# A change to a kernel

A Trainium2 kernel in Tile for eight cores. Each change is traced through the code before it is run; then its result is given, and at the end why.

## The inputs

From the reference program:

~~~python
D_MODEL = 1024
BATCH = 1
SEQ = 512
DEPTH = 2
CHUNK = 64
RMS_EPS = 1e-6
S5_WIDTH = 512
S5_GROUP_CH = 16
S5_GROUPS = S5_WIDTH // S5_GROUP_CH
S5_STATE = 64
ML_HEADS = 4
ML_HEAD_DIM = 128
ML_WIDTH = ML_HEADS * ML_HEAD_DIM
ML_CONV = 4
AB_IN = S5_WIDTH + 3 * ML_WIDTH
AB_OUT = S5_WIDTH + ML_WIDTH
SWA_Q_HEADS = 16
SWA_KV_HEADS = 2
SWA_GROUP = SWA_Q_HEADS // SWA_KV_HEADS
SWA_HEAD_DIM = 64
SWA_WINDOW = 128
SWA_WIN_CHUNKS = SWA_WINDOW // CHUNK
SWA_QKV = (SWA_Q_HEADS + 2 * SWA_KV_HEADS) * SWA_HEAD_DIM
N_REL_BUCKETS = 32
REL_MAX_DIST = 128
D_FF = 2816
FFN_CONV = 3
N_EVEN = (DEPTH + 1) // 2
N_ODD = DEPTH // 2
kernel_name = 'hybrid_s5_mlstm_swa_convffn'
~~~

The reference program's inputs, by name, type and shape, before any split over the cores:

~~~text
x: bfloat16 [1, 512, 1024]
rel_bias: bfloat16 [32, 16]
norm_mix_g: bfloat16 [2, 1024]
norm_ffn_g: bfloat16 [2, 1024]
norm_final_g: bfloat16 [1024]
ffn_w_up: bfloat16 [2, 1024, 5632]
ffn_conv_w: bfloat16 [2, 3, 2816]
ffn_conv_b: bfloat16 [2, 2816]
ffn_w_down: bfloat16 [2, 2816, 1024]
ab_w_in: bfloat16 [1, 1024, 2048]
s5_log_dt: bfloat16 [1, 32]
s5_a_re: bfloat16 [1, 32, 64]
s5_a_im: bfloat16 [1, 32, 64]
s5_b_re: bfloat16 [1, 32, 64, 16]
s5_b_im: bfloat16 [1, 32, 64, 16]
s5_c_re: bfloat16 [1, 32, 16, 64]
s5_c_im: bfloat16 [1, 32, 16, 64]
s5_d: bfloat16 [1, 512]
s5_w_glu: bfloat16 [1, 512, 512]
ml_conv_w: bfloat16 [1, 4, 512]
ml_conv_b: bfloat16 [1, 512]
ml_w_q: bfloat16 [1, 4, 128, 128]
ml_w_k: bfloat16 [1, 4, 128, 128]
ml_w_gates: bfloat16 [1, 1536, 8]
ml_b_gates: bfloat16 [1, 8]
ml_norm_g: bfloat16 [1, 512]
ab_w_out: bfloat16 [1, 1024, 1024]
swa_w_qkv: bfloat16 [1, 1024, 1280]
swa_b_qkv: bfloat16 [1, 1280]
swa_sinks: bfloat16 [1, 16]
swa_w_o: bfloat16 [1, 1024, 1024]
~~~

## The kernel

This version passes the check below. Parts that the changes do not touch are left out, as marked.

~~~python
# ... lines 1 to 4 stand in the diff
BF = mybir.dt.bfloat16
HF = mybir.dt.float16
F32 = mybir.dt.float32
I32 = mybir.dt.int32
ACT = mybir.ActivationFunctionType
OP = mybir.AluOpType
AX = mybir.AxisListType
ALL = ("core_a", "core_b", "hbm")
# ... lines 13 to 39 left out
NTAU = 9
NREV = 8
NJ = 65
NN = NTAU + NREV + NJ
def _bucket(rel):
    nb, max_exact = 16, 8
    n = np.abs(rel)
    scaled = np.log(np.maximum(n, 1) / max_exact) / np.log(128 / max_exact) * (nb - max_exact)
# ... lines 48 to 76 stand in the diff
    with (
# ... lines 78 to 81 left out
    ):
        def psum():
            return PS.tile([128, 512], F32, name="ps", tag="ps")
        def psumb(dt=BF):
            return PS.tile([128, 1024], dt, name="psb", tag="ps")
# ... lines 87 to 90 left out
        def prep(shape):
            return WK.tile(shape, F32, name="prep", tag="prep", bufs=4)
# ... lines 93 to 158 stand in the diff
        SP.dma_start(out=WKk[:], in_=ins["ml_w_k"][0, 0])
        wg8 = W.tile([128, 3, 8], BF, name="wg8")
        wg = ins["ml_w_gates"]
# ... lines 162 to 203 stand in the diff
        qib = [[W.tile([128, 8, 256], HF, name=f"QI{i}{h}") for h in range(2)] for i in range(2)]
        XN = [xnb[i % 2] for i in range(NX)]
# ... lines 206 to 208 left out
        GR = [W.tile([16, 256], F32, name=f"GR{h}") for h in range(2)]
        G2 = [W.tile([64, 256], HF, name=f"G2{h}") for h in range(2)]
# ... lines 211 to 228 stand in the diff
        V.memset(onesD[:], 1.0 / 1024)
# ... lines 230 to 233 left out
        hT = [W.tile([128, 8, 32], F32, name=f"hT{h}") for h in range(2)]
        pt = psumb()
        for d in range(8):
            T.transpose(pt[:, d * 64:(d + 1) * 64], xo[:, d * 128:(d + 1) * 128], idb[0:64, 0:64])
# ... lines 238 to 247 stand in the diff
        n_sems = 2 * (2 * NX + 3)
        with tc.collective(replica_groups=GROUPS, shared_outs=shared, sems=n_sems) as cc:
            free = list(cc.sems)
            def exchange(dst, src, dsta, **kw):
                s = free.pop(0)
                inc = cc.remote_dma_broadcast_einops(dst, src, remote_sem=s, **kw)
                cc.wait_inc(s, inc, acquire=[dsta])
            def rsqrt(y, src, eps, n):
# ... lines 256 to 259 left out
                for _ in range(2):
                    V.tensor_tensor(u[:], y, y, op=OP.mult)
                    V.tensor_tensor(u[:], u[:], xh[:], op=OP.mult)
                    V.scalar_tensor_tensor(y, u[:], 1.5, y, op0=OP.subtract, op1=OP.mult)
            def norm_scale(h, gcol, dst):
# ... lines 265 to 271 stand in the diff
                rs = WK.tile([128, 1, 32], F32, name="rs")
                rsqrt(rs[:, 0, :], p[:, 0:32], 1e-6, 32)
                V.tensor_tensor(dst, hg, rs[:].broadcast_to([128, 8, 32]), op=OP.mult)
# ... lines 275 to 286 left out
            def send_partials(i, h, lhs, rhs, nk):
                po = PO[i][h]
                for d2 in range(4):
                    p = psum()
                    for e in range(2):
                        d = 2 * d2 + e
                        for k in range(nk):
                            mm(p[:, e * 256:(e + 1) * 256], lhs(k, d), rhs(k), k == 0, k == nk - 1)
                    src = p[:].rearrange("p (d s t) -> p d s t", d=2, s=8)
                    dst = po[:, :, 2 * d2:2 * d2 + 2, :].rearrange("p s d t -> p d s t")
                    if d2 % 2 == 0:
                        A.copy(dst, src)
                    else:
                        V.tensor_copy(dst, src)
                exchange(QI[i][h][:], po[:].rearrange("p s d t -> p s (d t)"), QI[i][h][:], rearrange="R p S f -> S p R f")
# ... lines 302 to 305 left out
            are = W.tile([128, 4], F32, name="are")
            V.tensor_scalar(are[:], p[:, 0:4], -1e-4, None, op0=OP.min)
            aim = W.tile([128, 4], F32, name="aim")
            V.tensor_copy(aim[:], p[:, 4:8])
            dtt = W.tile([128, 4], F32, name="dtt")
            A.activation(dtt[:], ldt[:], ACT.Exp)
# ... lines 312 to 341 stand in the diff
            t2 = W.tile([128, 4], F32, name="t2")
            rden = W.tile([128, 4], F32, name="rden")
# ... lines 344 to 349 stand in the diff
            V.tensor_tensor(t1[:], nr[:], are[:], op=OP.mult)
            V.tensor_tensor(t2[:], ms[:, :, 1], aim[:], op=OP.mult)
            V.tensor_tensor(t1[:], t1[:], t2[:], op=OP.add)
            V.tensor_tensor(qr[:], t1[:], rden[:], op=OP.mult)
            V.tensor_tensor(t1[:], ms[:, :, 1], are[:], op=OP.mult)
# ... lines 355 to 360 stand in the diff
                return t[:].unsqueeze(2).broadcast_to([128, 4, 16])
            Bc = W.tile([128, 4, 16], F32, name="Bc")
            Bs = W.tile([128, 4, 16], F32, name="Bs")
# ... lines 364 to 366 left out
            V.tensor_tensor(Bc[:], Bc[:], tb[:], op=OP.add)
            V.tensor_tensor(Bs[:], sbB[:], bc16(qr), op=OP.mult)
# ... lines 369 to 379 stand in the diff
                return t[:].unsqueeze(2).broadcast_to([128, 4, n, 16])
# ... lines 381 to 387 stand in the diff
            SM = W.tile([128, 4, 4, 128], BF, name="SM")
# ... lines 389 to 399 stand in the diff
            Cc = W.tile([128, 4, 16], F32, name="Cc")
            Cs = W.tile([128, 4, 16], F32, name="Cs")
# ... lines 402 to 404 left out
            V.tensor_scalar(Cs[:].rearrange("p g c -> p (g c)"), p[:, 64:128], -1.0, None, op0=OP.mult)
            RR = W.tile([128, 4, 9, 16], BF, name="RR")
            RM = W.tile([128, 4, 9, 16], BF, name="RM")
# ... lines 408 to 420 stand in the diff
                mm(pk[:, :, g, :], Bpad[:, g, 64:192], RR[:, g, 1:8:2, :], True, False)
                mm(pk[:, :, g, :], Bpad[:, g, 0:128], RR[:, g, 0:8:2, :], False, True)
# ... lines 423 to 445 stand in the diff
            QT = W.tile([128, 512], HF, name="QT")
            VN = W.tile([128, 4, 128], HF, name="VN")
            OG = W.tile([128, 512], HF, name="OG")
            YY = W.tile([128, 512], HF, name="YY")
            Fb = W.tile([128, 512], F32, name="Fb")
            Mb = W.tile([128, 512], F32, name="Mb")
# ... lines 452 to 457 left out
            def s1(h):
                hs = 256 * h
                pu = psum()
                for d in range(8):
                    mm(pu[:, 0:256].rearrange("p (r t) -> p r t", r=8), WIN[:, d, 0:128], xk(0, h, d), d == 0, d == 7)
                pus = pu[0:64, 0:256].rearrange("p (j s) -> p s j", s=8)
# ... lines 464 to 470 stand in the diff
                A.copy(XMB[:, 3 + hs:3 + hs + 256], px[:, 0:256])
                pv = psum()
# ... lines 473 to 475 left out
                A.copy(vT[:], pv[:, 0:256])
                pc = psum()
# ... lines 478 to 486 stand in the diff
                mm(pq[:, 0:256], WQ[:], xc[:], True, True)
                mm(pq[:, 256:512], WKk[:], xc[:], True, True)
                A.activation(QT[:, hs:hs + 256], pq[:, 0:256], ACT.Copy, scale=0.5)
# ... lines 490 to 500 left out
            def s2(h):
                j0 = 32 * h
                ps = psum()
                for w_, base in ((SL, 0), (SM, 128)):
                    for g in range(4):
                        for i in range(4):
# ... lines 507 to 513 stand in the diff
                for g in range(4):
# ... lines 515 to 521 stand in the diff
                for g in range(4):
                    o = pi[0:32, g * 128:(g + 1) * 128].rearrange("p (t c) -> p t c", t=8)
                    mm(o, zc[:, g, :], RR[:, g, 1:9, :], True, False)
# ... lines 525 to 528 left out
                for n, tau in enumerate((1, 3, 5, 7)):
                    mm(py[0:64, (tau - 1) * 32:256], KP[:, n, :], U2[h][:, 0:(9 - tau) * 32], n == 0, False)
                for t in range(8):
# ... lines 532 to 541 stand in the diff
                hs = 256 * h
                pg = psum()
                mm(pg[:, 256:512], selF, GR[h][:], True, True)
# ... lines 545 to 551 left out
                V.scalar_tensor_tensor(ls[:], f, 0.0, ab[:], op0=OP.min, op1=OP.subtract)
                V.tensor_tensor_scan(Fb[:, hs:hs + 256], onef[:], ls[:], 0.0 if h == 0 else Fb[:, 255:256], op0=OP.mult, op1=OP.add)
                a = tmpf()
# ... lines 555 to 561 stand in the diff
                V.tensor_copy(acol[:, 2 * h:2 * h + 2], pa[:, 0:2])
                pe = psum()
# ... lines 564 to 569 left out
                for t in range(nt):
                    c0 = 128 if t == 2 * h + 1 else 0
                    diag = t >= 2 * h
                    pS = psum()
                    mm(pS[:, c0:256], KT[:, t * 128:(t + 1) * 128], QT[:, hs + c0:hs + 256], True, True)
                    D = tmpf()
                    V.tensor_scalar(D[:, c0:256], Mb[:, hs + c0:hs + 256], acol[:, t:t + 1], 0.0, op0=OP.subtract, op1=OP.max)
# ... lines 577 to 583 stand in the diff
                    for e in range(c0 // 128, 2):
                        mm(pd[:, e:e + 1], Wm[:, e * 128:(e + 1) * 128], ones[:, 0:1], t == 0 and e == 0, t == nt - 1)
                sq = tmpb(BF)
# ... lines 587 to 595 left out
                cf = WK.tile([128, 2], F32, name="cf")
                rsqrt(cf[:], dd[:], 0.0, 2)
# ... lines 598 to 604 stand in the diff
            def s4(h):
                hs = 256 * h
                pz = psum()
# ... lines 608 to 622 stand in the diff
            s4(1)
            _tap(tc, "YY", YY[:])
# ... lines 625 to 637 stand in the diff
                G.memset(GB[0][m][:, 0:2], 0.0)
            def ffn(l, h):
                hs = 256 * h
                xi = 1 + 2 * l
                vs, acts = [], []
# ... lines 643 to 648 left out
                for m in range(3):
# ... lines 650 to 655 left out
                    vs.append(v)
                for m in range(3):
                    n = 128 if m < 2 else 96
# ... lines 659 to 669 stand in the diff
                kn = (128, 128, 96)
                send_partials(xi, h, lambda k, d: WDN[l][0:kn[k], k, d * 128:(d + 1) * 128], lambda k: acts[k][0:kn[k], :], 3)
# ... lines 672 to 679 left out
            HK = W.tile([128, 128], BF, name="HK")
            for e in range(2):
                src = fd[e:e + 1, 0:128]
# ... lines 683 to 689 stand in the diff
            G.tensor_copy(B0[:], B1[:, 0, :])
            G.memset(B0[:, 0:64], -1e30)
            snf = W.tile([128, 1], F32, name="snf")
            G.tensor_copy(snf[:], snk[:])
            AK = W.tile([128, 576], HF, name="AK")
            G.memset(AK[:, 0:64], 0.0)
            AQ = W.tile([128, 512], HF, name="AQ")
            AV = W.tile([128, 8, 64], HF, name="AV")
            AVT = W.tile([64, 576], HF, name="AVT")
            G.memset(AVT[:, 0:64], 0.0)
            def attn(h):
                hs = 256 * h
# ... lines 702 to 716 stand in the diff
                V.tensor_copy(AV[:, 4 * h:4 * h + 4, :], pw[:, 0:256].rearrange("p (c v) -> p c v", c=4))
                pS = psum()
# ... lines 719 to 754 left out
            def final(h):
                xf = WK.tile([128, 8, 32], BF, name="xf")
                norm_scale(h, 32, xf[:])
# ... lines 758 to 764 stand in the diff
                    eng = SP if q % 2 == 0 else A
                    eng.dma_start(out=out[0, 256 * h:256 * h + 256, 256 * q:256 * q + 256].rearrange("(r t) f -> t r f", r=8),
                                  in_=FR[h][32 * q:32 * q + 32, :, :])
# ... lines 768 to 773 stand in the diff
# ... lines 774 to 788 left out
~~~

## The check

Each version is built for the chip and then run in the instruction-level simulator with its race detector on. The run must end, and the outputs must be finite and agree with the reference within bounds. A version can fail by a data race, a semaphore race, a deadlock, NaN or inf, wrong values, a read of memory that it has not written, or a refusal by the build. The simulator fills memory that was never written with NaN and refuses most reads of bytes that still belong to an earlier tile. Tile gives a tile its slot at its first write; tiles of one tag take their slots in the order in which the code first writes them, while other ready work may be reordered; a deadlock over slots is found when the kernel is built. The race detector takes semaphore waits and drains, with what follows from them, as order. Queue order serves between TensorE's matmuls and transposes, except in the row-tile case below; on another engine it does not order a compute instruction's write after an earlier compute instruction's read, whatever the distance. It also counts as data races, when nothing orders them, two engines on one PSUM bank and 32-partition quadrant, reads included; two matmuls from different row tiles of one tiling mode into one bank and quadrant; and two Pool instructions in which different Q7 cores both read or both write the same 16 partitions, the cores being counted from each operand's start partition. A wait on an engine's compute instruction covers its earlier compute instructions. Most reads of SBUF or PSUM bytes last written under another tensor's name are refused, padding included.

## Change 1, to the kernel above

~~~diff
--- before.py
+++ after.py
@@ -1,4 +1,5 @@
 import math
+import ml_dtypes
 import numpy as np
 import concourse.bass as bass
 from concourse import mybir
@@ -48,29 +49,35 @@
     large = np.minimum(max_exact + scaled.astype(np.int32), nb - 1)
     return (rel > 0).astype(np.int32) * nb + np.where(n < max_exact, n, large)
 def _constants():
-    c = np.zeros((128, 5 * 128 + NN + 2), np.float32)
     p = np.arange(128)
+    c = np.zeros((128, 384), np.float32)
     c[:, 0:128] = np.eye(128)
     c[:, 128:256] = (p[None, :] >= p[:, None])
-    c[:16, 256:384] = ((p[:16] % 4) == 0)[:, None]
-    c[:16, 384:512] = ((p[:16] % 4) == 1)[:, None]
-    c[:, 512:640] = ((p[:, None] // 64 == p[None, :] // 64) & (p[:, None] % 64 == 63 - p[None, :] % 64))
+    c[:, 256:384] = ((p[:, None] // 64 == p[None, :] // 64) & (p[:, None] % 64 == 63 - p[None, :] % 64))
     n = np.concatenate([np.arange(9), np.arange(7, -1, -1), 8 * np.arange(65)])
-    c[:, 640:640 + NN] = n[None]
-    c[:64, 640 + NN] = -1.0
-    c[64:, 640 + NN] = 1.0
-    c[:64, 641 + NN] = 0.25
-    c[64:, 641 + NN] = 0.5
+    f = np.zeros((128, NN + 2), np.float32)
+    f[:, 0:NN] = n[None]
+    f[:64, NN] = -1.0
+    f[64:, NN] = 1.0
+    f[:, NN + 1] = 1e-6
+    sel = np.zeros((16, 272), np.float32)
+    for s in range(8):
+        for a in range(2):
+            sel[a * 4 + s // 2, 256 + 2 * s + a] = 0.25
+    sel[:, 0:128] = ((p[:16] % 4) == 0)[:, None]
+    sel[:, 128:256] = ((p[:16] % 4) == 1)[:, None]
     hot = np.zeros((32, 192), np.float32)
     rel = np.arange(191) - 127
     hot[_bucket(rel), np.arange(191)] = 1.0
-    return c, hot
+    return c.astype(ml_dtypes.bfloat16), f, sel, hot
 def kernel(tc, ins, outs):
     nc = tc.nc
     out = outs[0]
     V, A, T, G, SP = nc.vector, nc.scalar, nc.tensor, nc.gpsimd, nc.sync
-    cn, hn = _constants()
+    cn, fn, sn, hn = _constants()
     c_dram = nc.inline_tensor(cn, name="kconst")
+    f_dram = nc.inline_tensor(fn, name="kfloat")
+    s_dram = nc.inline_tensor(sn, name="ksel")
     h_dram = nc.inline_tensor(hn, name="khot")
     pid = SP.partition_id()
     pid = SP.snap(pid, min_val=0, max_val=7)
@@ -93,66 +100,48 @@
         def mm(o, l, r, start, stop):
             T.matmul(o, l, r, start=start, stop=stop)
         xo = W.tile([64, 1024], BF, name="xo")
-        xv = ins["x"]
-        for h in range(2):
-            SP.dma_start(out=xo[32 * h:32 * h + 32, :], in_=xv[0, bass.ds(pid * 32 + 256 * h, 32), :])
-        cst = W.tile([128, 642 + NN], F32, name="cst")
+        xv = ins["x"][0].rearrange("(h t) d -> h t d", h=2)
+        SP.dma_start(out=xo[:], in_=xv[:, bass.ds(pid * 32, 32), :])
+        cst = W.tile([128, 384], BF, name="cst")
         A.dma_start(out=cst[:], in_=c_dram[:, :])
-        rows = W.tile([80, 128], BF, name="rows")
-        V.memset(rows[:], 0.0)
+        rows = W.tile([40, 128], BF, name="rows")
         A.dma_start(out=rows[0:16, :], in_=ins["norm_mix_g"][:, :].rearrange("l (d p) -> (l d) p", p=128))
         A.dma_start(out=rows[16:32, :], in_=ins["norm_ffn_g"][:, :].rearrange("l (d p) -> (l d) p", p=128))
         A.dma_start(out=rows[32:40, :], in_=ins["norm_final_g"][:].rearrange("(d p) -> d p", p=128))
-        WIN = W.tile([128, 8, 384], BF, name="WIN")
-        wi = ins["ab_w_in"][0].rearrange("(d p) c -> p d c", p=128)
-        hd = pid // 2
-        hf = pid % 2
-        SP.dma_start(out=WIN[:, :, 0:64], in_=wi[:, :, bass.ds(pid * 64, 64)])
-        SP.dma_start(out=WIN[:, :, 128:256], in_=wi[:, :, bass.ds(hd * 128 + 512, 128)])
-        SP.dma_start(out=WIN[:, :, 64:128], in_=wi[:, :, bass.ds(pid * 64 + 1536, 64)])
-        SP.dma_start(out=WIN[:, :, 320:384], in_=wi[:, :, bass.ds(pid * 64 + 1024, 64)])
-        SP.dma_start(out=WIN[:, :, 256:320], in_=wi[:, :, bass.ds(hd * 128 - hf * 64 + 1088, 64)])
+        cf32 = W.tile([128, NN + 2], F32, name="cf32")
+        A.dma_start(out=cf32[:], in_=f_dram[:, :])
+        def rep2(ap):
+            return bass.AP(ap.tensor, ap.offset, [[64, 4], [0, 2], [1, 64]])
         r2 = W.tile([8, 128], BF, name="r2")
-        for e in range(2):
-            A.dma_start(out=r2[0:4, 64 * e:64 * e + 64], in_=ins["s5_a_re"][0])
-            A.dma_start(out=r2[4:8, 64 * e:64 * e + 64], in_=ins["s5_a_im"][0])
+        A.dma_start(out=r2[0:4, :].rearrange("g (e s) -> g e s", e=2), in_=rep2(ins["s5_a_re"][0]))
+        A.dma_start(out=r2[4:8, :].rearrange("g (e s) -> g e s", e=2), in_=rep2(ins["s5_a_im"][0]))
         ldt = W.tile([128, 4], BF, name="ldt")
         A.dma_start(out=ldt[:], in_=ins["s5_log_dt"][0:1, :].broadcast_to([128, 4]))
         bA = W.tile([128, 4, 16], BF, name="bA")
         bB = W.tile([128, 4, 16], BF, name="bB")
         bre = ins["s5_b_re"][0].rearrange("g p c -> p g c")
         bim = ins["s5_b_im"][0].rearrange("g p c -> p g c")
-        SP.dma_start(out=bA[0:64], in_=bre)
-        SP.dma_start(out=bA[64:128], in_=bim)
-        SP.dma_start(out=bB[0:64], in_=bim)
-        SP.dma_start(out=bB[64:128], in_=bre)
+        A.dma_start(out=bA[0:64], in_=bre)
+        A.dma_start(out=bA[64:128], in_=bim)
+        WIN = W.tile([128, 8, 384], BF, name="WIN")
+        wi = ins["ab_w_in"][0].rearrange("(d p) c -> p d c", p=128)
+        hd = pid // 2
+        hf = pid % 2
+        SP.dma_start(out=WIN[:, :, 128:256], in_=wi[:, :, bass.ds(hd * 128 + 512, 128)])
+        rows2 = W.tile([7, 128], BF, name="rows2")
+        V.memset(rows2[:], 0.0)
+        SP.dma_start(out=rows2[0:4, :], in_=ins["ml_conv_w"][0])
+        SP.dma_start(out=rows2[4:5, :], in_=ins["ml_conv_b"][:, :])
+        SP.dma_start(out=rows2[5:6, 64:128], in_=ins["ml_norm_g"][:, :])
+        SP.dma_start(out=rows2[6:7, 64:128], in_=ins["s5_d"][:, :])
+        SP.dma_start(out=WIN[:, :, 0:64], in_=wi[:, :, bass.ds(pid * 64, 64)])
+        SP.dma_start(out=WIN[:, :, 64:128], in_=wi[:, :, bass.ds(pid * 64 + 1536, 64)])
+        SP.dma_start(out=WIN[:, :, 320:384], in_=wi[:, :, bass.ds(pid * 64 + 1024, 64)])
+        SP.dma_start(out=WIN[:, :, 256:320], in_=wi[:, :, bass.ds(hd * 128 - hf * 64 + 1088, 64)])
         cA = W.tile([64, 128], BF, name="cA")
         cB = W.tile([64, 128], BF, name="cB")
-        cre = ins["s5_c_re"][0].rearrange("g c p -> (g c) p")
-        cim = ins["s5_c_im"][0].rearrange("g c p -> (g c) p")
-        SP.dma_start(out=cA[:, 0:64], in_=cre)
-        SP.dma_start(out=cA[:, 64:128], in_=cim)
-        SP.dma_start(out=cB[:, 0:64], in_=cim)
-        SP.dma_start(out=cB[:, 64:128], in_=cre)
-        SP.dma_start(out=rows[64:68, :], in_=ins["ml_conv_w"][0])
-        SP.dma_start(out=rows[68:69, :], in_=ins["ml_conv_b"][:, :])
-        SP.dma_start(out=rows[69:70, 64:128], in_=ins["ml_norm_g"][:, :])
-        SP.dma_start(out=rows[72:73, 64:128], in_=ins["s5_d"][:, :])
-        fcw = ins["ffn_conv_w"]
-        fcb = ins["ffn_conv_b"]
-        for l in range(2):
-            for m in range(3):
-                n = 128 if m < 2 else 96
-                SP.dma_start(out=rows[40 + l * 9 + m * 3:43 + l * 9 + m * 3, 0:n], in_=fcw[l, :, m * 128:m * 128 + n])
-        for m in range(3):
-            n = 128 if m < 2 else 96
-            SP.dma_start(out=rows[58 + 2 * m:60 + 2 * m, 0:n], in_=fcb[:, m * 128:m * 128 + n])
-        bq = ins["swa_b_qkv"]
-        SP.dma_start(out=rows[70:71, :], in_=bq[:, bass.ds(pid * 128, 128)])
-        kvh = pid // 4
-        for e in range(2):
-            SP.dma_start(out=rows[71:72, 64 * e:64 * e + 64], in_=bq[:, bass.ds(kvh * 64 + 1024, 64)])
-        SP.dma_start(out=rows[73:74, 0:64], in_=bq[:, bass.ds(kvh * 64 + 1152, 64)])
+        SP.dma_start(out=cA[:, 0:64], in_=ins["s5_c_re"][0].rearrange("g c p -> (g c) p"))
+        SP.dma_start(out=cA[:, 64:128], in_=ins["s5_c_im"][0].rearrange("g c p -> (g c) p"))
         WQ = W.tile([128, 128], BF, name="WQ")
         WKk = W.tile([128, 128], BF, name="WKk")
         SP.dma_start(out=WQ[:], in_=ins["ml_w_q"][0, 0])
@@ -162,42 +151,55 @@
         SP.dma_start(out=wg8[:, 0:2, :], in_=wg[0, 0:256, :].rearrange("(t p) g -> p t g", p=128))
         SP.dma_start(out=wg8[64:128, 2, :], in_=wg[0, bass.ds(hf * 64 + 256, 64), :])
         SP.dma_start(out=wg8[0:64, 2, :], in_=wg[0, bass.ds(320 - hf * 64, 64), :])
-        bg = W.tile([16, 1], BF, name="bg")
-        for s in range(8):
-            SP.dma_start(out=bg[2 * s:2 * s + 2, :], in_=ins["ml_b_gates"][0].rearrange("(a h o) -> h a o", a=2, o=1)[s // 2])
+        bg = W.tile([8, 1], BF, name="bg")
+        SP.dma_start(out=bg[:, :], in_=ins["ml_b_gates"][0].unsqueeze(1))
+        sel = W.tile([16, 272], F32, name="sel")
+        SP.dma_start(out=sel[:], in_=s_dram[:, :])
         WGLU = W.tile([64, 8, 64], BF, name="WGLU")
         SP.dma_start(out=WGLU[:], in_=ins["s5_w_glu"][0].rearrange("(r p) c -> p r c", p=64))
         WOUT = W.tile([128, 1024], BF, name="WOUT")
+        wo2 = ins["ab_w_out"][0].rearrange("(a r) d -> a r d", a=2)
         SP.dma_start(out=WOUT[0:64, :], in_=ins["ab_w_out"][0, bass.ds(pid * 64, 64), :])
         SP.dma_start(out=WOUT[64:128, :], in_=ins["ab_w_out"][0, bass.ds(pid * 64 + 512, 64), :])
-        WUP, WDN = [], []
-        for l in range(2):
-            wu = W.tile([128, 8, 704], BF, name=f"wu{l}")
+        fcr = W.tile([11, 352], BF, name="fcr")
+        V.memset(fcr[:], 0.0)
+        WUP = [W.tile([128, 8, 704], BF, name=f"wu{l}") for l in range(2)]
+        WDN = [W.tile([128, 3, 1024], BF, name=f"wd{l}") for l in range(2)]
+        WQKV = W.tile([128, 8, 320], BF, name="WQKV")
+        WO = W.tile([128, 1024], BF, name="WO")
+        hot = W.tile([32, 192], F32, name="hot")
+        rb = W.tile([32, 2], BF, name="rb")
+        snk = W.tile([128, 1], BF, name="snk")
+        kvh = pid // 4
+        def load_up(l):
             src = ins["ffn_w_up"][l].rearrange("(d p) c -> p d c", p=128)
             for d0 in range(0, 8, 4):
-                SP.dma_start(out=wu[:, d0:d0 + 4, 0:352], in_=src[:, d0:d0 + 4, bass.ds(pid * 352, 352)])
-                SP.dma_start(out=wu[:, d0:d0 + 4, 352:704], in_=src[:, d0:d0 + 4, bass.ds(pid * 352 + 2816, 352)])
-            wd = W.tile([128, 3, 1024], BF, name=f"wd{l}")
-            SP.dma_start(out=wd[:, 0:2, :], in_=ins["ffn_w_down"][l, 0:256, :].rearrange("(m p) d -> p m d", p=128))
-            SP.dma_start(out=wd[0:96, 2, :], in_=ins["ffn_w_down"][l, 256:352, :])
-            WUP.append(wu)
-            WDN.append(wd)
-            if l == 0:
-                WQKV = W.tile([128, 8, 320], BF, name="WQKV")
-                src = ins["swa_w_qkv"][0].rearrange("(d p) c -> p d c", p=128)
-                SP.dma_start(out=WQKV[:, :, 0:128], in_=src[:, :, bass.ds(pid * 128, 128)])
-                SP.dma_start(out=WQKV[:, :, 128:192], in_=src[:, :, bass.ds(kvh * 64 + 1024, 64)])
-                SP.dma_start(out=WQKV[:, :, 192:256], in_=src[:, :, bass.ds(kvh * 64 + 1024, 64)])
-                SP.dma_start(out=WQKV[:, :, 256:320], in_=src[:, :, bass.ds(kvh * 64 + 1152, 64)])
-                WO = W.tile([128, 1024], BF, name="WO")
-                SP.dma_start(out=WO[:], in_=ins["swa_w_o"][0])
-                hot = W.tile([32, 192], F32, name="hot")
-                SP.dma_start(out=hot[:], in_=h_dram[:, :])
-                rb = W.tile([32, 2], BF, name="rb")
-                SP.dma_start(out=rb[:], in_=ins["rel_bias"][:, :])
-                snk = W.tile([128, 1], BF, name="snk")
-                for e in range(2):
-                    SP.dma_start(out=snk[64 * e:64 * e + 64, :], in_=ins["swa_sinks"][0:1, e:e + 1].broadcast_to([64, 1]))
+                SP.dma_start(out=WUP[l][:, d0:d0 + 4, 0:352], in_=src[:, d0:d0 + 4, bass.ds(pid * 352, 352)])
+                SP.dma_start(out=WUP[l][:, d0:d0 + 4, 352:704], in_=src[:, d0:d0 + 4, bass.ds(pid * 352 + 2816, 352)])
+        def load_dn(l):
+            SP.dma_start(out=WDN[l][:, 0:2, :], in_=ins["ffn_w_down"][l, 0:256, :].rearrange("(m p) d -> p m d", p=128))
+            SP.dma_start(out=WDN[l][0:96, 2, :], in_=ins["ffn_w_down"][l, 256:352, :])
+        def load_rows3():
+            SP.dma_start(out=fcr[0:6, :], in_=ins["ffn_conv_w"].rearrange("l j c -> (l j) c"))
+            SP.dma_start(out=fcr[6:8, :], in_=ins["ffn_conv_b"][:, :])
+            bq = ins["swa_b_qkv"]
+            SP.dma_start(out=fcr[8:9, 0:128], in_=bq[:, bass.ds(pid * 128, 128)])
+            for e in range(2):
+                SP.dma_start(out=fcr[9:10, 64 * e:64 * e + 64], in_=bq[:, bass.ds(kvh * 64 + 1024, 64)])
+            SP.dma_start(out=fcr[10:11, 0:64], in_=bq[:, bass.ds(kvh * 64 + 1152, 64)])
+        def load_attn():
+            src = ins["swa_w_qkv"][0].rearrange("(d p) c -> p d c", p=128)
+            SP.dma_start(out=WQKV[:, :, 0:128], in_=src[:, :, bass.ds(pid * 128, 128)])
+            SP.dma_start(out=WQKV[:, :, 128:192], in_=src[:, :, bass.ds(kvh * 64 + 1024, 64)])
+            SP.dma_start(out=WQKV[:, :, 192:256], in_=src[:, :, bass.ds(kvh * 64 + 1024, 64)])
+            SP.dma_start(out=WQKV[:, :, 256:320], in_=src[:, :, bass.ds(kvh * 64 + 1152, 64)])
+            SP.dma_start(out=WO[:], in_=ins["swa_w_o"][0])
+            SP.dma_start(out=hot[:], in_=h_dram[:, :])
+            SP.dma_start(out=rb[:], in_=ins["rel_bias"][:, :])
+            for e in range(2):
+                SP.dma_start(out=snk[64 * e:64 * e + 64, :], in_=ins["swa_sinks"][0:1, e:e + 1].broadcast_to([64, 1]))
+        def gate(dst, dep):
+            V.tensor_copy(dst, dep)
         NX = 4
         xnb = [[W.tile([128, 8, 8, 32], HF, name=f"XN{i}{h}") for h in range(2)] for i in range(2)]
         pob = [[W.tile([128, 8, 8, 32], HF, name=f"PO{i}{h}") for h in range(2)] for i in range(1)]
@@ -211,18 +213,17 @@
         GA = [qib[1][h][0:64] for h in range(2)]
         FS = [W.tile([128, 256], BF, name=f"FS{h}") for h in range(2)]
         FR = [xnb[0][h][:].rearrange("p r d t -> p r (d t)").bitcast(BF) for h in range(2)]
-        idb = W.tile([128, 128], BF, name="idb")
-        V.tensor_copy(idb[:], cst[:, 0:128])
+        idb = cst[:, 0:128]
         idh = W.tile([128, 128], HF, name="idh")
-        V.tensor_copy(idh[:], cst[:, 0:128])
-        trib = W.tile([128, 128], HF, name="trib")
-        G.tensor_copy(trib[:], cst[:, 128:256])
-        flipb = W.tile([128, 128], BF, name="flipb")
-        G.tensor_copy(flipb[:], cst[:, 512:640])
-        sgn = cst[:, 640 + NN:641 + NN]
-        scl = cst[:, 641 + NN:642 + NN]
-        selI = cst[0:16, 256:384]
-        selF = cst[0:16, 384:512]
+        V.tensor_copy(idh[:], idb)
+        trib = cst[:, 128:256]
+        flipb = cst[:, 256:384]
+        eyef = W.tile([128, 128], F32, name="eyef")
+        G.tensor_copy(eyef[:], idb)
+        sgn = cf32[:, NN:NN + 1]
+        eps = cf32[:, NN + 1:NN + 2]
+        selI = sel[:, 0:128]
+        selF = sel[:, 128:256]
         ones = W.tile([128, 128], BF, name="ones")
         V.memset(ones[:], 1.0)
         onesD = W.tile([128, 128], BF, name="onesD")
@@ -238,10 +239,10 @@
         ptv = pt[:, 0:512].rearrange("p (d k) -> p d k", d=8)
         for h in range(2):
             V.tensor_copy(hT[h][:], ptv[:, :, 32 * h:32 * h + 32])
-        PRM = W.tile([128, 80], F32, name="PRM")
+        PRG = W.tile([128, 40], F32, name="PRG")
         pr = psumb()
-        T.transpose(pr[:, 0:80], rows[:, :], idb[0:80, 0:80])
-        V.tensor_copy(PRM[:], pr[:, 0:80])
+        T.transpose(pr[:, 0:40], rows[:, :], idb[0:40, 0:40])
+        V.tensor_copy(PRG[:], pr[:, 0:40])
         GROUPS = [list(range(8))]
         shared = [t[:] for i in range(2) for h in range(2) for t in (xnb[i][h], qib[i][h])]
         shared += [t[:] for t in GR]
@@ -265,7 +266,7 @@
                 sq = WK.tile([128, 8, 32], BF, name="sq")
                 A.activation(sq[:], hT[h][:], ACT.Square)
                 hg = tmpf()[:].rearrange("p (d t) -> p d t", d=8)
-                G.tensor_tensor(hg, hT[h][:], PRM[:, gcol:gcol + 8].unsqueeze(2).broadcast_to([128, 8, 32]), op=OP.mult)
+                V.tensor_tensor(hg, hT[h][:], PRG[:, gcol:gcol + 8].unsqueeze(2).broadcast_to([128, 8, 32]), op=OP.mult)
                 p = psum()
                 for d in range(8):
                     mm(p[:, 0:32], onesD[:], sq[:, d, :], d == 0, d == 7)
@@ -312,30 +313,30 @@
             rd = W.tile([128, 4, 1], F32, name="rd")
             V.tensor_tensor(rd[:, :, 0], are[:], dtt[:], op=OP.mult)
             th = W.tile([128, 4, 1], F32, name="th")
-            V.tensor_tensor(th[:, :, 0], aim[:], dtt[:], op=OP.mult)
-            nl = cst[:, 640:640 + NN]
-            ang = prep([128, 2, 4, NN])
-            V.tensor_tensor(ang[:, 0], th[:].broadcast_to([128, 4, NN]), nl.unsqueeze(1).broadcast_to([128, 4, NN]), op=OP.mult)
-            V.tensor_scalar(ang[:, 1], ang[:, 0], math.pi / 2, None, op0=OP.add)
-            kk = prep([128, 2, 4, NN])
+            V.scalar_tensor_tensor(th[:, :, 0], aim[:], 1.0 / (2 * math.pi), dtt[:], op0=OP.mult, op1=OP.mult)
+            nl = cf32[:, 0:NN]
+            NP = NTAU + NREV
             MAGIC = 12582912.0
-            V.tensor_scalar(kk[:], ang[:], 1.0 / (2 * math.pi), None, op0=OP.mult)
-            V.tensor_scalar(kk[:], kk[:], MAGIC, None, op0=OP.add)
-            V.tensor_scalar(kk[:], kk[:], MAGIC, None, op0=OP.subtract)
-            V.scalar_tensor_tensor(ang[:].rearrange("p a g n -> p (a g n)"), kk[:].rearrange("p a g n -> p (a g n)"),
-                                   -2 * math.pi, ang[:].rearrange("p a g n -> p (a g n)"), op0=OP.mult, op1=OP.add)
-            V.tensor_scalar(ang[:], ang[:], 3.1415925, -3.1415925, op0=OP.min, op1=OP.max)
-            sc = W.tile([128, 2, 4, NN], F32, name="sc")
-            A.activation(sc[:], ang[:], ACT.Sin)
-            sinT, cosT = sc[:, 0], sc[:, 1]
-            NP = NTAU + NREV
+            def sincos(lo, n, name):
+                tn = prep([128, 2, 4, n])
+                V.tensor_tensor(tn[:, 0], th[:].broadcast_to([128, 4, n]), nl[:, lo:lo + n].unsqueeze(1).broadcast_to([128, 4, n]), op=OP.mult)
+                V.tensor_scalar(tn[:, 1], tn[:, 0], 0.25, None, op0=OP.add)
+                kk = prep([128, 2, 4, n])
+                V.tensor_scalar(kk[:], tn[:], MAGIC, None, op0=OP.add)
+                f = "p a g n -> p (a g n)"
+                V.scalar_tensor_tensor(tn[:].rearrange(f), kk[:].rearrange(f), MAGIC, tn[:].rearrange(f), op0=OP.subtract, op1=OP.subtract)
+                o = W.tile([128, 2, 4, n], F32, name=name)
+                A.activation(o[:], tn[:], ACT.Sin, scale=-2 * 3.1415925)
+                return o[:, 0], o[:, 1]
             mag = W.tile([128, 4, NP], F32, name="mag")
             V.tensor_tensor(mag[:], rd[:].broadcast_to([128, 4, NP]), nl[:, 0:NP].unsqueeze(1).broadcast_to([128, 4, NP]), op=OP.mult)
             A.activation(mag[:], mag[:], ACT.Exp)
+            sinP, cosP = sincos(0, NP, "scP")
             mc = W.tile([128, 4, NP], F32, name="mc")
-            V.tensor_tensor(mc[:], mag[:], cosT[:, :, 0:NP], op=OP.mult)
+            V.tensor_tensor(mc[:], mag[:], cosP, op=OP.mult)
             ms = W.tile([128, 4, NP], F32, name="ms")
-            V.tensor_tensor(ms[:], mag[:], sinT[:, :, 0:NP], op=OP.mult)
+            V.tensor_tensor(ms[:], mag[:], sinP, op=OP.mult)
+            sinT, cosT = sincos(NP, NJ, "scT")
             nr = W.tile([128, 4], F32, name="nr")
             V.tensor_scalar(nr[:], mc[:, :, 1], -1.0, None, op0=OP.add)
             t1 = W.tile([128, 4], F32, name="t1")
@@ -344,6 +345,7 @@
             V.tensor_tensor(t1[:], are[:], are[:], op=OP.mult)
             V.tensor_tensor(t2[:], aim[:], aim[:], op=OP.mult)
             V.tensor_tensor(t1[:], t1[:], t2[:], op=OP.add)
+            V.tensor_scalar(t1[:], t1[:], 4.0, None, op0=OP.mult)
             V.reciprocal(rden[:], t1[:])
             qr = W.tile([128, 4], F32, name="qr")
             qi = W.tile([128, 4], F32, name="qi")
@@ -355,6 +357,8 @@
             V.tensor_tensor(t2[:], nr[:], aim[:], op=OP.mult)
             V.tensor_tensor(t1[:], t1[:], t2[:], op=OP.subtract)
             V.tensor_tensor(qi[:], t1[:], rden[:], op=OP.mult)
+            V.tensor_copy(bB[0:64], bA[64:128])
+            V.tensor_copy(bB[64:128], bA[0:64])
             sbB = W.tile([128, 4, 16], F32, name="sbB")
             V.tensor_scalar(sbB[:], bB[:], sgn, None, op0=OP.mult)
             def bc16(t):
@@ -369,11 +373,11 @@
             V.tensor_tensor(tb[:], bA[:], bc16(qi), op=OP.mult)
             V.tensor_tensor(Bs[:], Bs[:], tb[:], op=OP.subtract)
             Bpad = W.tile([128, 4, 192], BF, name="Bpad")
-            G.memset(Bpad[:], 0.0)
+            V.memset(Bpad[:], 0.0)
             for g in range(4):
                 V.tensor_copy(Bpad[:, g, 64 + 16 * g:80 + 16 * g], Bc[:, g, :])
             Wt = W.tile([128, 4, 8, 64], BF, name="Wt")
-            G.memset(Wt[:], 0.0)
+            V.memset(Wt[:], 0.0)
             wa = prep([128, 4, 8, 16])
             wb = prep([128, 4, 8, 16])
             def b4(t, n):
@@ -381,7 +385,7 @@
             def m4(t, lo, n):
                 return t[:, :, lo:lo + n].unsqueeze(3).broadcast_to([128, 4, n, 16])
             V.tensor_tensor(wa[:], b4(Bc, 8), m4(mc, NTAU, 8), op=OP.mult)
-            G.tensor_tensor(wb[:], b4(Bs, 8), m4(ms, NTAU, 8), op=OP.mult)
+            V.tensor_tensor(wb[:], b4(Bs, 8), m4(ms, NTAU, 8), op=OP.mult)
             for g in range(4):
                 V.tensor_tensor(Wt[:, g, :, 16 * g:16 * g + 16], wa[:, g], wb[:, g], op=OP.add)
             SL = W.tile([128, 4, 4, 128], BF, name="SL")
@@ -389,11 +393,13 @@
             for g in range(4):
                 p = psumb()
                 for i in range(4):
-                    T.transpose(p[:, i * 128:(i + 1) * 128], Wt[:, g, 2 * i:2 * i + 2, :].rearrange("p s c -> p (s c)"), idb[:])
+                    T.transpose(p[:, i * 128:(i + 1) * 128], Wt[:, g, 2 * i:2 * i + 2, :].rearrange("p s c -> p (s c)"), idb)
                 pv = p[:, 0:512].rearrange("p (i s) -> p i s", i=4)
                 A.copy(SL[:, g], pv)
                 V.tensor_copy(SM[:, g, :, 0:64], pv[:, :, 64:128])
                 V.tensor_scalar(SM[:, g, :, 64:128], pv[:, :, 0:64], -1.0, None, op0=OP.mult)
+            V.tensor_copy(cB[:, 0:64], cA[:, 64:128])
+            V.tensor_copy(cB[:, 64:128], cA[:, 0:64])
             p = psumb()
             T.transpose(p[:, 0:64], cA[:, :], idb[0:64, 0:64])
             T.transpose(p[:, 64:128], cB[:, :], idb[0:64, 0:64])
@@ -408,13 +414,21 @@
             ra = prep([128, 4, 9, 16])
             rb_ = prep([128, 4, 9, 16])
             V.tensor_tensor(ra[:], b4(Cc, 9), m4(mc, 0, 9), op=OP.mult)
-            G.tensor_tensor(rb_[:], b4(Cs, 9), m4(ms, 0, 9), op=OP.mult)
+            V.tensor_tensor(rb_[:], b4(Cs, 9), m4(ms, 0, 9), op=OP.mult)
             V.tensor_tensor(RR[:], ra[:], rb_[:], op=OP.add)
             ra2 = prep([128, 4, 9, 16])
             rb2 = prep([128, 4, 9, 16])
             G.tensor_tensor(ra2[:], b4(Cs, 9), m4(mc, 0, 9), op=OP.mult)
             G.tensor_tensor(rb2[:], b4(Cc, 9), m4(ms, 0, 9), op=OP.mult)
             G.tensor_tensor(RM[:], ra2[:], rb2[:], op=OP.subtract)
+            PR2 = W.tile([128, 7], F32, name="PR2")
+            p = psumb()
+            T.transpose(p[:, 0:7], rows2[:, :], idb[0:7, 0:7])
+            V.tensor_copy(PR2[:], p[:, 0:7])
+            hp2 = W.tile([128, 7], F32, name="hp2")
+            V.tensor_scalar(hp2[:], PR2[:], 0.5, None, op0=OP.mult)
+            p25 = W.tile([128, 1], F32, name="p25")
+            V.tensor_scalar(p25[:], PR2[:, 6:7], 0.25, None, op0=OP.mult)
             p = psum()
             pk = p[:, 0:256].rearrange("p (t g c) -> p t g c", t=4, g=4)
             for g in range(4):
@@ -423,23 +437,23 @@
             KP = W.tile([128, 4, 64], BF, name="KP")
             V.tensor_copy(KP[0:64], p[0:64, 0:256].rearrange("p (t c) -> p t c", t=4))
             V.tensor_copy(KP[64:128, 1:4, :], p[64:128, 64:256].rearrange("p (t c) -> p t c", t=3))
-            V.scalar_tensor_tensor(KP[64:128, 0, :], cst[64:128, 64:128], PRM[64:128, 72:73], p[64:128, 0:64], op0=OP.mult, op1=OP.add)
+            V.scalar_tensor_tensor(KP[64:128, 0, :], idb[64:128, 64:128], p25[64:128], p[64:128, 0:64], op0=OP.mult, op1=OP.add)
             r8 = W.tile([128, 4, 32], F32, name="r8")
-            G.tensor_copy(r8[:], mag[:, :, 8:9].broadcast_to([128, 4, 32]))
+            V.tensor_copy(r8[:], mag[:, :, 8:9].broadcast_to([128, 4, 32]))
             Z = W.tile([128, 4, 65], F32, name="Z")
             V.memset(Z[:, :, 0:1], 0.0)
-            PRH = W.tile([128, 80], F32, name="PRH")
-            G.tensor_scalar(PRH[:], PRM[:], 0.5, None, op0=OP.mult)
             DML = W.tile([128, 4, 128], HF, name="DML")
             for j in range(4):
-                G.tensor_scalar(DML[:, j, :], idh[:], PRM[:, 64 + j:65 + j], None, op0=OP.mult)
+                V.tensor_scalar(DML[:, j, :], idh[:], PR2[:, j:j + 1], None, op0=OP.mult)
             wg16 = W.tile([128, 3, 8, 2], BF, name="wg16")
             for e in range(2):
                 G.tensor_copy(wg16[:, :, e::2, :], wg8[:].rearrange("p t (a s) -> p t s a", a=2))
+            bgf = W.tile([8, 1], F32, name="bgf")
+            V.tensor_copy(bgf[:], bg[:])
+            p = psum()
+            mm(p[0:16, 0:1], sel[0:8, 256:272], bgf[:], True, True)
             bg4 = W.tile([16, 1], F32, name="bg4")
-            G.tensor_scalar(bg4[:], bg[:], 0.25, None, op0=OP.mult)
-            WOs = WOUT
-            G.tensor_scalar(WOs[:], WOUT[:], scl, None, op0=OP.mult)
+            V.tensor_copy(bg4[:], p[0:16, 0:1])
             XMB = W.tile([128, 515], HF, name="XMB")
             G.memset(XMB[:, 0:3], 0.0)
             KT = W.tile([128, 512], HF, name="KT")
@@ -464,7 +478,7 @@
                 V.tensor_copy(U2[h][0:64, 32:288].rearrange("p (s j) -> p s j", s=8), pus)
                 V.tensor_copy(U2[h][64:128, 0:256].rearrange("p (s j) -> p s j", s=8), pus)
                 A.activation(OG[64:128, hs:hs + 256], pu[64:128, 0:256], ACT.Tanh, scale=0.5)
-                G.tensor_scalar(OG[64:128, hs:hs + 256], OG[64:128, hs:hs + 256], 1.0, PRM[64:128, 69:70], op0=OP.add, op1=OP.mult)
+                V.tensor_scalar(OG[64:128, hs:hs + 256], OG[64:128, hs:hs + 256], 1.0, hp2[64:128, 5:6], op0=OP.add, op1=OP.mult)
                 px = psum()
                 for d in range(8):
                     mm(px[:, 0:256].rearrange("p (r t) -> p r t", r=8), WIN[:, d, 128:256], xk(0, h, d), d == 0, d == 7)
@@ -478,9 +492,9 @@
                 for j in range(4):
                     mm(pc[:, 0:256], DML[:, j, :], XMB[:, hs + j:hs + j + 256], j == 0, j == 3)
                 tz = tmpf()
-                A.activation(tz[:], pc[:, 0:256], ACT.Tanh, bias=PRH[:, 68:69], scale=0.5)
+                A.activation(tz[:], pc[:, 0:256], ACT.Tanh, bias=hp2[:, 4:5], scale=0.5)
                 zz = tmpf()
-                V.tensor_scalar(zz[:], pc[:, 0:256], PRM[:, 68:69], None, op0=OP.add)
+                V.tensor_scalar(zz[:], pc[:, 0:256], PR2[:, 4:5], None, op0=OP.add)
                 xc = tmpb()
                 V.scalar_tensor_tensor(xc[:], tz[:], 1.0, zz[:], op0=OP.add, op1=OP.mult)
                 pq = psum()
@@ -507,7 +521,7 @@
                             mm(ps[:, base + g * 32:base + g * 32 + 32], w_[:, g, i, :], U2[h][:, (2 * i + 1) * 32:(2 * i + 2) * 32], i == 0, i == 3)
                 m1 = tmpf()[:, 0:128].rearrange("p (g j) -> p g j", g=4)
                 m2 = tmpf()[:, 0:128].rearrange("p (g j) -> p g j", g=4)
-                tab = slice(NP + j0 + 1, NP + j0 + 33)
+                tab = slice(j0 + 1, j0 + 33)
                 V.tensor_tensor(m1, ps[:, 0:128].rearrange("p (g j) -> p g j", g=4), cosT[:, :, tab], op=OP.mult)
                 V.tensor_tensor(m2, ps[:, 128:256].rearrange("p (g j) -> p g j", g=4), sinT[:, :, tab], op=OP.mult)
                 V.tensor_tensor(m1, m1, m2, op=OP.add)
@@ -515,7 +529,7 @@
                     V.tensor_tensor_scan(Z[:, g, j0 + 1:j0 + 33], r8[:, g, :], m1[:, g, :], Z[:, g, j0:j0 + 1], op0=OP.mult, op1=OP.add)
                 zc = WK.tile([128, 4, 32], BF, name="zc")
                 zs = WK.tile([128, 4, 32], BF, name="zs")
-                tab = slice(NP + j0, NP + j0 + 32)
+                tab = slice(j0, j0 + 32)
                 V.tensor_tensor(zc[:], Z[:, :, j0:j0 + 32], cosT[:, :, tab], op=OP.mult)
                 V.tensor_tensor(zs[:], Z[:, :, j0:j0 + 32], sinT[:, :, tab], op=OP.mult)
                 pi = psum()
@@ -532,10 +546,10 @@
                     mm(py[0:64, t * 32:(t + 1) * 32], YI[:, t].rearrange("p g c -> p (g c)"), idb[0:32, 0:32], False, t == 7)
                 y = py[0:64, 0:256]
                 sq = tmpf()[0:64, :]
-                A.activation(sq, y, ACT.Square)
+                A.activation(sq, y, ACT.Square, scale=4.0)
                 V.tensor_scalar(sq, sq, 0.044715, 1.0, op0=OP.mult, op1=OP.add)
                 V.tensor_tensor(sq, sq, y, op=OP.mult)
-                A.activation(sq, sq, ACT.Tanh, scale=math.sqrt(2 / math.pi))
+                A.activation(sq, sq, ACT.Tanh, scale=4 * math.sqrt(2 / math.pi))
                 V.scalar_tensor_tensor(G2[h][:], sq, 1.0, y, op0=OP.add, op1=OP.mult)
                 exchange(GA[h], G2[h][:], GA[h], repeat="R p f -> S p R f")
             def s3(h):
@@ -555,7 +569,7 @@
                 V.tensor_tensor(a[:], pg[:, 0:256], Fb[:, hs:hs + 256], op=OP.subtract)
                 V.tensor_tensor_scan(Mb[:, hs:hs + 256], a[:], a[:], 0.0 if h == 0 else Mb[:, 255:256], op0=OP.max, op1=OP.max)
                 mt = tmpf()
-                G.tensor_tensor(mt[:], Fb[:, hs:hs + 256], Mb[:, hs:hs + 256], op=OP.add)
+                V.tensor_tensor(mt[:], Fb[:, hs:hs + 256], Mb[:, hs:hs + 256], op=OP.add)
                 pa = psum()
                 for e in range(2):
                     mm(pa[:, e:e + 1], a[0:1, e * 128:(e + 1) * 128], onef[0:1, 0:1], True, True)
@@ -577,7 +591,7 @@
                     Db = tmpb()
                     A.activation(Db[:, c0:256], D[:, c0:256], ACT.Exp, scale=-1.0)
                     if diag:
-                        V.tensor_tensor(Db[:, c0:c0 + 128], Db[:, c0:c0 + 128], trib[:], op=OP.mult)
+                        V.tensor_tensor(Db[:, c0:c0 + 128], Db[:, c0:c0 + 128], trib, op=OP.mult)
                     Wm = tmpb()
                     V.scalar_tensor_tensor(Wm[:, c0:256], pS[:, c0:256], 128 ** -0.5, Db[:, c0:256], op0=OP.mult, op1=OP.mult)
                     mm(pn[:, c0:256], VN[:, t, :], Wm[:, c0:256], t == 0, t == nt - 1)
@@ -598,7 +612,7 @@
                 hi = slice(64, 128)
                 pc = psum()
                 for e in range(2):
-                    mm(pc[hi, e * 128:(e + 1) * 128], cf[:, e:e + 1].broadcast_to([128, 64]), cst[:, 0:128], True, True)
+                    mm(pc[hi, e * 128:(e + 1) * 128], cf[:, e:e + 1].broadcast_to([128, 64]), eyef[:], True, True)
                 og = tmpf()
                 V.tensor_tensor(og[hi], pc[hi, 0:256], OG[hi, hs:hs + 256], op=OP.mult)
                 V.tensor_tensor(YY[hi, hs:hs + 256], pn[hi, 0:256], og[hi], op=OP.mult)
@@ -608,15 +622,22 @@
                 for r in range(8):
                     mm(pz[0:64, 0:256], WGLU[:, r, :], GA[h][:, r, :], r == 0, r == 7)
                 tg = WK.tile([64, 256], HF, name="tg")
-                A.activation(tg[:], pz[0:64, 0:256], ACT.Tanh, scale=0.25)
+                A.activation(tg[:], pz[0:64, 0:256], ACT.Tanh)
                 V.scalar_tensor_tensor(YY[0:64, hs:hs + 256].rearrange("p (j s) -> p s j", s=8),
                                        tg[:].rearrange("p (s j) -> p s j", s=8), 1.0,
                                        G2[h][:].rearrange("p (s j) -> p s j", s=8), op0=OP.add, op1=OP.mult)
-                send_partials(0, h, lambda k, d: WOs[:, d * 128:(d + 1) * 128], lambda k: YY[:, hs:hs + 256], 1)
+                send_partials(0, h, lambda k, d: WOUT[:, d * 128:(d + 1) * 128], lambda k: YY[:, hs:hs + 256], 1)
             s1(0)
+            gate(WUP[0][0:1, 0, 0:1], XN[0][1][0:1, 0, 0, 0:1])
+            gate(WUP[0][0:1, 0, 352:353], XN[0][1][0:1, 0, 0, 0:1])
+            load_rows3()
+            load_up(0)
+            load_dn(0)
             s2(0)
             s1(1)
             s2(1)
+            gate(WQKV[0:1, 0, 0:1], GR[1][0:1, 0:1])
+            load_attn()
             s3(0)
             s4(0)
             s3(1)
@@ -625,13 +646,23 @@
             _tap(tc, "U2", U2[0][:])
             _tap(tc, "QT", QT[:])
             _tap(tc, "XMB", XMB[:])
+            PRF = W.tile([128, 3, 11], F32, name="PRF")
+            NBF = W.tile([128, 3, 8], F32, name="NBF")
+            p = psumb()
+            for m in range(3):
+                n = 128 if m < 2 else 96
+                T.transpose(p[0:n, m * 16:m * 16 + 11], fcr[:, m * 128:m * 128 + n], idb[0:11, 0:11])
+            for m in range(3):
+                n = 128 if m < 2 else 96
+                V.tensor_copy(PRF[0:n, m], p[0:n, m * 16:m * 16 + 11])
+                V.tensor_scalar(NBF[0:n, m], p[0:n, m * 16:m * 16 + 8], 0.5, None, op0=OP.mult)
             DF = []
             for l in range(2):
                 df = W.tile([128, 3, 3, 128], HF, name=f"DF{l}")
                 for m in range(3):
+                    n = 128 if m < 2 else 96
                     for j in range(3):
-                        c = 40 + l * 9 + m * 3 + j
-                        G.tensor_scalar(df[:, m, j, :], idh[:], PRM[:, c:c + 1], None, op0=OP.mult)
+                        V.tensor_scalar(df[0:n, m, j, 0:n], idh[0:n, 0:n], PRF[0:n, m, l * 3 + j:l * 3 + j + 1], None, op0=OP.mult)
                 DF.append(df)
             GB = [[W.tile([128, 514], HF, name=f"GB{m}") for m in range(3)]] * 2
             for m in range(3):
@@ -659,11 +690,10 @@
                     p = psum()
                     for j in range(3):
                         mm(p[0:n, 0:256], DF[l][0:n, m, j, 0:n], GB[l][m][0:n, hs + j:hs + j + 256], j == 0, j == 2)
-                    c = 58 + 2 * m + l
                     t = tmpb()
-                    A.activation(t[0:n], p[0:n, 0:256], ACT.Tanh, bias=PRH[0:n, c:c + 1], scale=0.5)
+                    A.activation(t[0:n], p[0:n, 0:256], ACT.Tanh, bias=NBF[0:n, m, 6 + l:7 + l], scale=0.5)
                     u = tmpb()
-                    V.scalar_tensor_tensor(u[0:n], p[0:n, 0:256], PRM[0:n, c:c + 1], vs[m][0:n], op0=OP.add, op1=OP.mult)
+                    V.scalar_tensor_tensor(u[0:n], p[0:n, 0:256], PRF[0:n, m, 6 + l:7 + l], vs[m][0:n], op0=OP.add, op1=OP.mult)
                     a = WK.tile([128, 256], HF, name=f"fa{m}")
                     V.scalar_tensor_tensor(a[0:n], t[0:n], 1.0, u[0:n], op0=OP.add, op1=OP.mult)
                     acts.append(a)
@@ -683,7 +713,7 @@
                 hank = bass.AP(src.tensor, src.offset, [[1, 64], [1, 128]])
                 SP.dma_start(out=HK[64 * e:64 * e + 64, :], in_=hank)
             p = psum()
-            mm(p[:, 0:128], flipb[:], HK[:], True, True)
+            mm(p[:, 0:128], flipb, HK[:], True, True)
             B1 = W.tile([128, 1, 128], F32, name="B1")
             A.copy(B1[:, 0, :], p[:, 0:128])
             B0 = W.tile([128, 128], F32, name="B0")
@@ -702,15 +732,15 @@
                 pq = psum()
                 for d in range(8):
                     mm(pq[:, 0:256].rearrange("p (r t) -> p r t", r=8), WQKV[:, d, 0:128], xk(2, h, d), d == 0, d == 7)
-                A.activation(AQ[:, hs:hs + 256], pq[:, 0:256], ACT.Identity, bias=PRM[:, 70:71])
+                A.activation(AQ[:, hs:hs + 256], pq[:, 0:256], ACT.Identity, bias=PRF[:, 0, 8:9])
                 pk_ = psum()
                 for d in range(8):
                     mm(pk_[:, 0:256].rearrange("p (r t) -> p r t", r=8), WQKV[:, d, 128:256], xk(2, h, d), d == 0, d == 7)
-                A.activation(AK[:, 64 + hs:320 + hs], pk_[:, 0:256], ACT.Identity, bias=PRM[:, 71:72])
+                A.activation(AK[:, 64 + hs:320 + hs], pk_[:, 0:256], ACT.Identity, bias=PRF[:, 0, 9:10])
                 pv = psum()
                 for d in range(8):
                     mm(pv[0:64, 0:256].rearrange("p (r t) -> p r t", r=8), WQKV[:, d, 256:320], xk(2, h, d), d == 0, d == 7)
-                A.activation(AVT[:, 64 + hs:320 + hs], pv[0:64, 0:256], ACT.Identity, bias=PRM[0:64, 73:74])
+                A.activation(AVT[:, 64 + hs:320 + hs], pv[0:64, 0:256], ACT.Identity, bias=PRF[0:64, 0, 10:11])
                 pw = psumb(HF)
                 for c in range(4):
                     T.transpose(pw[:, c * 64:(c + 1) * 64], AVT[:, hs + 64 * c:hs + 64 * c + 128], idh[0:64, 0:64])
@@ -758,7 +788,7 @@
                 p = psumb()
                 for d in range(8):
                     q, e = d // 2, d % 2
-                    T.transpose(p[32 * q:32 * q + 32, e * 128:(e + 1) * 128], xf[:, d, :], idb[:])
+                    T.transpose(p[32 * q:32 * q + 32, e * 128:(e + 1) * 128], xf[:, d, :], idb)
                 A.copy(FS[h][:], p[:, 0:256])
                 exchange(FR[h], FS[h][:], FR[h], repeat="R p f -> S p R f")
                 for q in range(4):
@@ -768,6 +798,10 @@
             for h in range(2):
                 add_partials(0, h)
                 norm_send(1, h, 16)
+            gate(WUP[1][0:1, 0, 0:1], XN[1][1][0:1, 0, 0, 0:1])
+            gate(WUP[1][0:1, 0, 352:353], XN[1][1][0:1, 0, 0, 0:1])
+            load_up(1)
+            load_dn(1)
             _tap(tc, "h1", hT[0][:])
             for h in range(2):
                 ffn(0, h)
~~~

### Trace

1. The diff, hunk by hunk.
   - Constants: `cst` becomes bf16 [128,384]. New `kfloat` [128,NN+2] and `ksel` [16,272]; `scl` goes.
   - Loads: `xo` in one DMA; `rows` cut to 40 rows; `r2` through `rep2`; `rows2` [7,128]; `fcr` [11,352]; `bg` [8,1]; half of the `bB` and `cB` loads go.
   - Weight loads move into `load_up`, `load_dn`, `load_rows3` and `load_attn`, with `gate` copies on the vector engine.
   - `idb`, `trib`, `flipb` become views of `cst`; `eyef` is new; `PRG` replaces part of `PRM`.
   - Sine tables are split into `scP` and `scT`; B is scaled by 1/4.
   - Several Pool operations move to the vector engine; `PR2`, `hp2`, `p25` and a matmul for `bg4` are new.
   - s1 to s4: new scalars and scales; table indices lose `NP`.
   - `PRF`, `NBF` and `DF` are built after s4(1); ffn and attn read them.

2. Constants. `n` has 9+8+65 = 82 entries, and NN = 9+8+65 = 82. `sgn` reads column 82 and `eps` column 83 of an 84-wide tile. In `sel`, columns 0:128 and 128:256 hold the old selectors, and 256:272 the bias map. All are fully loaded by DMA before use. Zeros, ones and 0.25 lose nothing in their types.

3. `rows`. Is anything unwritten now that the memset is gone? The DMAs write 0:16, 16:32 and 32:40, each 128 wide, so all 40 rows are covered. `T.transpose(pr[:, 0:40], rows[:, :], idb[0:40, 0:40])` matches, and `final` uses `gcol` 32, so columns 32:40. This closes.

4. `xo`. The source is `xv[:, bass.ds(pid * 32, 32), :]`, shape [2,32,1024], and the destination [64,1024]. Element order agrees: h=0 gives partitions 0..31 and h=1 gives 32..63, as the removed loop did. The last core reads rows 224..255 of each half. The element counts are both 65,536. The ranks differ, and whether the builder insists on equal shapes in a DMA is not settled by any printed line; the Trainium skill does not say. This stays a residual risk.

5. `rep2` gives [[64,4],[0,2],[1,64]] against `r2[0:4, :]` viewed as [4,2,64]. The zero step is on the source; the Trainium skill's page "DMA: Bandwidth & Descriptors" says a source may repeat. Values equal the two removed copies.

6. `bg`. Row 2s+a of the matmul output is 0.25·b[a·4+s//2]. The removed loop put `h a o`[s//2] in rows 2s and 2s+1, thus the same, and then scaled by 0.25. Operands are [8,16] and [8,1] in fp32, with contraction 8. `bgf` is copied first. Correct.

7. `rows2`. The memset covers seven rows, then rows 0:4 (conv), 4 (bias), 5 and 6 (columns 64:128). The transpose writes 7 bf16 columns, an odd count. Does that damage anything? The Trainium skill's page "PSUM — Partial Sum Buffer" says an odd count zeroes the half-word after the last element, and unit-step pairs otherwise land in place. Only column 7 of that tile is hit, and `V.tensor_copy(PR2[:], p[:, 0:7])` does not read it.

8. `fcr`. Rows 0:6 are (l j), 6:8 the bias, 8 the query, 9 the key, 10 the value. The whole is memset first. Transposes for m = 0,1,2 write columns 0:11, 16:27, 32:43; the zeroed strays are 11, 27 and 43, unread. All have 11 contraction rows starting at partition 0, so they share one row tile. All transposes precede the two vector reads in code, so a shared bank is ordered by the dependencies. `PRF[96:128, 2]` is never written, but `DF` and ffn read `0:n` with n = 96 there, and `DF` is likewise read only at `[0:n, m, j, 0:n]`. Attn reads `PRF[:, 0, 8:9]`, full height. Closed.

9. Sine. `th` is now in cycles. `tn[:, 0]` = th·n, and `tn[:, 1]` adds 0.25. `kk` = tn + MAGIC rounds to an integer. The next line gives (kk − MAGIC) − tn = −frac, within ±0.5, and the activation scale −6.283185 gives sin(2π·frac), argument at most 3.1415925 in size. Signs hold. `scP` covers 0:17 and `scT` starts at NP = 17, so `tab` = j0+1..j0+33 ends at 65 for j0 = 32, the table's width. `mag[:, :, 8:9]` is unchanged. The prep tag holds 4 slots; each `sincos` call takes two, released after their activation or subtraction, and the order tn, kk, tn, kk, wa, wb, ra, rb_, ra2, rb2 never needs five at once.

10. Scaling. t1·4 before the reciprocal makes qr and qi a quarter, so B and the S5 output are quarters; `p25` scales D likewise. Square with scale 4 gives y², and tanh with 4·sqrt(2/π) of (…)·y/4 matches. G2 was 2·gelu and is now gelu/2. `pz` was 2z with scale 0.25 and is now z/2 with scale 1: both z/2. YY was 4·sig·gelu times 0.25, and is now sig·gelu. The lower half had factor 0.5 from `scl`; `hp2[64:128, 5:6]` supplies it. `WOUT` unscaled is right.

11. Swapped copies. `bB[0:64]` from `bA[64:128]` gives b_im, and the other half b_re, as the removed DMAs did; `cB` swaps columns. Each has one input, so the two-input quadrant hazard does not arise. `KP[64:128, 0, :]` reads `idb` and `p25` from 64 and PSUM from 64.

12. Gates. `gate` writes one element of `WUP[0]` under its own name; `load_up(0)` overwrites it afterwards. The gated column pairs fall in the d0 = 0 DMAs. It reads `XN[0][1]`, which s1(1) also reads; the call that fills it lies in unprinted lines. No printed line between s1(0) and s1(1) sends it. `GR[1]` is read after s1(1), and s3 reads it without a printed exchange of its own, so the exchange must be earlier; the line itself is left out.

13. Could a remote core overwrite xnb while a gate still reads? `XN[2]` shares `XN[0]`. Another core sends XN[2] only after this core's later partials. `send_partials` waits on `V.tensor_copy(dst, src)`, and a wait on an engine's compute instruction covers its earlier compute instructions, the gate included. The same holds for `XN[1]` against `XN[3]`, with the ffn(0) and attn sends between.

14. Can a gate deadlock? SP waits on a vector copy that waits on arrivals whose sends precede it in the code on every core. Sends do not need the gated weights: `WUP[0]` is first used in ffn(0), `WQKV` in attn, `WUP[1]` in ffn(1). No cycle.

15. First reads of moved loads: `hot`, `rb` and `snk` come from `load_attn`, called before s3(0), and are used after the ffn definition. Space falls: `cst`, `idb`, `trib`, `flipb` and prep shrink more than `eyef`, `sel` and `fcr` add.

16. Weighing. Every traced value and first write holds. The riskiest new access is the gate read of a remotely written buffer, closed by the later vector copies inside `send_partials`. The remaining doubt is a build refusal over the `xo` DMA's ranks or the odd transposes. The forecast is a pass.

Verdict before the run: it passes the check (chance of passing: 77 in 100).

### Result

The version passed the check.

## Why change 1 passed

A near version produced NaN or inf:

~~~text
concourse.bass_interp.WorkerFailure: Worker process crashed during simulation: 2 (exit code 1), 3 (exit code 1), 4 (exit code 1), 6 (exit code 1), 7 (exit code 1)
Worker 2 raised bass_rust.NonfiniteError: psb_1008 has 384 nan elements, 27.27272727272727%
(The other workers' errors are in this exception's `raised`, and on stderr.)
~~~

From that version to this one:

~~~diff
--- before.py
+++ after.py
@@ -163,5 +163,5 @@
         SP.dma_start(out=WOUT[64:128, :], in_=ins["ab_w_out"][0, bass.ds(pid * 64 + 512, 64), :])
         fcr = W.tile([11, 352], BF, name="fcr")
-        V.memset(fcr[:, 0:128], 0.0)
+        V.memset(fcr[:], 0.0)
         WUP = [W.tile([128, 8, 704], BF, name=f"wu{l}") for l in range(2)]
         WDN = [W.tile([128, 3, 1024], BF, name=f"wd{l}") for l in range(2)]
~~~

The place that the near version breaks is `fcr`, a [11,352] tile that its loads only partly fill. `load_rows3` writes rows 0 to 7 across all 352 columns, but rows 8 and 9 only in columns 0:128 and row 10 only in 0:64. Later `T.transpose(p[0:n, m * 16:m * 16 + 11], fcr[:, m * 128:m * 128 + n], ...)` reads all 11 rows in three column blocks. `V.memset(fcr[:], 0.0)` fills the rest with zeros, so every byte read was written.

The near version clears only `fcr[:, 0:128]`. Rows 8 to 10 then hold the simulator's NaN from column 128 on. The m = 1 transpose turns them into 3 columns of 128 partitions: 384 of 128 × 11 = 1408 elements, 27.27%, exactly the message. The `psb` prefix is the name of the tile that `psumb` returns. Block m = 2 would give 3 × 96 = 288, so it is not the one reported.

The deciding rule is the check's: memory that was never written is filled with NaN, and here the NaN that the transpose carried into the `psb` tile fails. Apart from the copy into `PRF`, no printed line reads the spoiled columns of m = 1 and 2: `NBF` takes eight columns and `attn` reads `PRF[:, 0, 8:9]` to `PRF[0:64, 0, 10:11]`. No chip run of the near version is shown.

The trace in hindsight. The forecast was right. Step 8 decided it, with "The whole is memset first", though step 16 named the gate read as riskiest.

Step 1 is false in "half of the bB and cB loads go": both `bB` loads and both `cB` loads go. Step 8 is false in "the two vector reads": three trips of two make six.

The pass settles, for the build and simulator, step 4's doubt over the `xo` ranks and step 16's over odd transposes. Steps 12 to 14 rested on left-out send lines, and step 9 on the left-out allocation of `tb`.

To carry over. When parameter rows of different lengths are packed into one tile and transposed by column block, check that every row is written across every block read, including columns whose results nobody uses.
